# A change to a kernel

A Trainium2 kernel in raw Bass. Each change is traced through the code before it is run; then its result is given, and at the end why.

## The inputs

From the reference program:

~~~python
D_MODEL = 1024
BATCH = 1
SEQ = 256
DEPTH = 2
CONF_WIDTH = 512
CONF_KERNEL = 31
SSM_D_INNER = 1024
SSM_HEADDIM = 64
SSM_HEADS = SSM_D_INNER // SSM_HEADDIM
SSM_GROUPS = 2
SSM_STATE = 128
SSM_CONV = 4
SSM_CHUNK = 128
SSM_XBC = SSM_D_INNER + 2 * SSM_GROUPS * SSM_STATE
ATTN_HEADS = 8
ATTN_HEAD_DIM = 64
ATTN_WIDTH = ATTN_HEADS * ATTN_HEAD_DIM
MOBA_BLOCK = 256
MOBA_TOPK = 3
MOBA_Q_CHUNK = 64
FFN_DENSE = 2816
N_EXPERTS = 8
MOE_TOPK = 2
FFN_EXPERT = 3584
N_BRANCHES = 3
EPS = 1e-6
IN_SPLITS = (2 * CONF_WIDTH, SSM_D_INNER, SSM_XBC, SSM_HEADS, 3 * ATTN_WIDTH, N_BRANCHES * D_MODEL)
IN_WIDTH = 2 * CONF_WIDTH + SSM_D_INNER + SSM_XBC + SSM_HEADS + 3 * ATTN_WIDTH + N_BRANCHES * D_MODEL
kernel_name = 'hybrid_conformer_ssd_moba_moe_block'
~~~

The reference program's inputs, by name, type and shape:

~~~text
x: float32 [1, 256, 1024]
c: float32 [1, 1024]
norm1_w: float32 [2, 1024]
norm2_w: float32 [2, 1024]
ada_w: float32 [2, 1024, 6144]
ada_b: float32 [2, 6144]
w_in: float32 [2, 1024, 8208]
conf_conv_w: float32 [2, 31, 512]
conf_conv_b: float32 [2, 512]
conf_ln_w: float32 [2, 512]
conf_ln_b: float32 [2, 512]
conf_out: float32 [2, 512, 1024]
ssm_conv_w: float32 [2, 4, 1536]
ssm_conv_b: float32 [2, 1536]
ssm_dt_bias: float32 [2, 16]
ssm_A_log: float32 [2, 16]
ssm_D: float32 [2, 16]
ssm_norm_w: float32 [2, 1024]
ssm_out: float32 [2, 1024, 1024]
attn_out: float32 [2, 512, 1024]
mix_out: float32 [2, 1024, 1024]
ffn_w_gate: float32 [1, 1024, 2816]
ffn_w_up: float32 [1, 1024, 2816]
ffn_w_down: float32 [1, 2816, 1024]
moe_router_w: float32 [1, 1024, 8]
moe_router_b: float32 [1, 8]
moe_w_gate: float32 [1, 8, 1024, 3584]
moe_w_up: float32 [1, 8, 1024, 3584]
moe_w_down: float32 [1, 8, 3584, 1024]
final_norm_w: float32 [1024]
~~~

## The kernel

This version passes the check below. Parts that the changes do not touch are left out, as marked.

~~~python
import concourse.bass as bass
from concourse import mybir
from contextlib import ExitStack
P = 128
D_MODEL, SEQ, DEPTH = 1024, 256, 2
KT = D_MODEL // P
TT = SEQ // P
CONF_WIDTH, CONF_TAPS = 512, 31
CT = CONF_WIDTH // P
HEADS_S, GROUPS = 16, 2
DI = 1024
XT = 12
SSM_TAPS = 4
HEADS_A, DH = 8, 64
IN_WIDTH = 8208
DT_COL = 3584
FFN_DENSE, FFN_EXPERT, EXPERTS = 2816, 3584, 8
# ... lines 18 to 23 left out
ADA_CHUNKS = 24
# ... lines 25 to 29 left out
HALF, QUARTER = 64, 32
# ... lines 31 to 50 left out
    plan, last, fills, nxt = {}, {}, [0] * SLOTS, 0
# ... lines 52 to 58 left out
        last[slot] = key
# ... lines 60 to 68 left out
def trunk(nc, x_cols, c_cols, par_cols, ada_units, dense_units, moe_units, out):
    fp32, i32 = mybir.dt.float32, mybir.dt.int32
    ALU, ACT, AX = mybir.AluOpType, mybir.ActivationFunctionType, mybir.AxisListType
    ds = bass.ds
    ORDER, PLAN, LAST, FILLS = ring_plan()
    UNIT, AT = expert_units()
    ctx = ExitStack()
    with ctx:
        def sb(name, shape, dt=fp32):
            return ctx.enter_context(nc.sbuf_tensor(name, shape, dt))
        def sem(name):
            return ctx.enter_context(nc.semaphore(name))
        ring = sb("ring", [P, SLOTS, 2048])
        proj = sb("proj", [P, 64, SEQ])
        aring = sb("aring", [P, ADA_SLOTS, 2048])
        xT = sb("xT", [P, KT, SEQ])
        hT = sb("hT", [P, KT, SEQ])
        sq = sb("sq", [P, KT, SEQ])
        xc = sb("xc", [P, XT, SEQ])
# ... lines 88 to 93 left out
        heads = sb("heads", [P, 1536])
        cbm = sb("cbm", [P, GROUPS, TT, P])
        ident = sb("ident", [P, P])
        ones = sb("ones", [P, P])
        triu = sb("triu", [P, P])
        striu = sb("striu", [P, P])
        amask = sb("amask", [P, 384])
        slot_f = sb("slot_f", [P, SEQ])
# ... lines 102 to 107 stand in the diff
        rs = sb("rs", [P, 3, SEQ])
        dts = sb("dts", [P, 5, TT, HEADS_S])
# ... lines 110 to 117 stand in the diff
        ps = ctx.enter_context(nc.psum_tensor("ps", [P, 8, 512], fp32))
        at, views = 0, {}
# ... lines 120 to 133 left out
        merged = hT
        hm = proj[:, 0:4, :].rearrange("p (b j) n -> p b j n", b=2)
        sil = proj[:, 4:6, :]
# ... lines 137 to 149 stand in the diff
                 + [proj[:, 48:56, :].rearrange("p a n -> p (a n)"), proj[:, 56:64, :].rearrange("p a n -> p (a n)"),
                    xc[:, 0:8, :].rearrange("p a n -> p (a n)"), misc[:, :], sq[:, :, :].rearrange("p a n -> p (a n)")])
# ... lines 152 to 170 left out
        rt = cdec[:, :, :].rearrange("p a b -> p (a b)")[:, 0:20 * TT * EXPERTS].rearrange(
            "p (i t e) -> p i t e", t=TT, e=EXPERTS)
        swap = heads[:, SEQ:2 * SEQ]
        OTHERS = EXPERTS - 1
# ... lines 175 to 180 stand in the diff
        unit_s = sem("expert_unit_consumed")
        esil_s = sem("expert_silu")
# ... lines 183 to 191 left out
        cst_s = sem("consts_made")
# ... lines 193 to 207 left out
        stk_s = sem("stacked_identity_made")
# ... lines 209 to 272 left out
        htm_s = sem("h_tm_ready")
# ... lines 274 to 276 left out
        rx_s = sem("router_exp")
        cum_s = sem("slots_mm")
# ... lines 279 to 284 stand in the diff
        gu_s = sem("gate_up_mm")
        sil_s = sem("silu_ready")
        hm_s = sem("h_mid_ready")
        dn_s = sem("down_mm")
        ye_s = sem("y_evacuated")
# ... lines 290 to 296 left out
        CF0 = 2
        def released(key):
            kind, l, a = key
# ... lines 300 to 349 left out
        def by_rows(eng, count, body):
            with eng.If(count <= HALF):
                body(HALF)
            with eng.Else():
                with eng.If(count <= P):
                    body(P)
                with eng.Else():
                    body(SEQ)
                eng.nop()
# ... lines 359 to 361 left out
        def expert_loop(eng, expert, between=None):
            def on(regs):
                return nc.snap(regs, engines=own, min_val=0, max_val=SEQ)
            own = [eng.engine]
            tag = f"experts_{eng.engine.name}"
            index, now, past = (nc.alloc_registers(f"{tag}_{what}", engines=own) for what in ("index", "now", "past"))
            nc.regs_mov(index, 0)
            nc.regs_mov(now, eng.value_load(cnt[0:1, 1:2], min_val=0, max_val=SEQ))
            nc.regs_mov(past, 0)
            tail, head, end = f"{tag}_tail", f"{tag}_head", f"{tag}_end"
            eng.br(head)
            places, to_form = {}, {}
            if between is not None:
                with nc.body(tail, valid_engines=own):
                    following = nc.snap(index, engines=own, min_val=1, max_val=EXPERTS - 1)
                    coming = on(now)
                    def place(size):
# ... lines 379 to 389 stand in the diff
                    to_form[SIZES[i + 1]] = eng.br_cond(count > SIZES[i], f"{tag}_{SIZES[i + 1]}",
                                                        f"{tag}_over_{SIZES[i - 1]}" if i else f"{tag}_{SIZES[0]}")
            for size, at in places.items():
                to_form[size].branch_hint(at)
# ... lines 394 to 400 stand in the diff
                    eng.br_lt(index, EXPERTS, on_true=tail if between is not None else head,
                              on_false=f"{tag}_{n}_last").branch_hint(ahead)
                with nc.body(f"{tag}_{n}_last", valid_engines=own):
                    eng.br(end)
            nc.switch_bb(end)
        @block.sync
        def _(sp):
            for i, a in enumerate(ADA_ORDER):
                sp.dma_start(ada_first[i], ada_units[a]).then_inc(afirst[i], 16)
                if i == 1:
                    sp.dma_start(xT[:, :, :], x_cols.rearrange("p (k n) -> p k n", k=KT)).then_inc(x_in_s, 16)
            for i, key in enumerate(ORDER):
                slot, _, before = PLAN[key]
                if before is not None:
                    sp.wait_ge(*released(before))
# ... lines 416 to 508 left out
        def _(pe):
# ... lines 510 to 639 left out
            for l in range(DEPTH):
# ... lines 641 to 778 left out
                if l == 0:
# ... lines 780 to 798 left out
                    pe.wait_ge(ye_s, 1)
                    pe.wait_ge(ared_s, ADA_CHUNKS - ADA_FIRST // 2)
                    for m in range(KT):
                        pe.wait_ge(cf_s, m + 1)
# ... lines 803 to 805 left out
                        last.then_inc(c_s, 1)
# ... lines 807 to 809 left out
            for t in range(TT):
                for m in range(KT):
                    last = nc.tensor.transpose(ps[:, 3 + 2 * t + m // 4, (m % 4) * P:(m % 4 + 1) * P],
                                               hT[:, m, t * P:(t + 1) * P], ident[:, :])
                last.then_inc(htr_s, 1)
                if t == 0:
# ... lines 816 to 867 stand in the diff
                        for t0, rows in blocks:
# ... lines 869 to 894 left out
                    def down_rows(g):
                        pe.wait_ge(ehte_s, S0 + g + 1)
                        for h in range(2):
                            w = rows1(arrived(("d", g, h)))
                            for t0, rows in blocks:
                                for i in range(2):
# ... lines 901 to 903 left out
                                    for c in range(max(2, P // rows)):
                                        dst, cols = y_bank(0, t0, rows, c)
# ... lines 906 to 908 left out
                    gate(0)
# ... lines 910 to 924 stand in the diff
                def quarter_rows(n):
                    def product(kind, g, bank):
# ... lines 927 to 949 left out
                    def down_quarter(g):
                        pe.wait_ge(ehte_s, S0 + g + 1)
                        for h in range(2):
                            w = rows1(arrived(("d", g, h)))
                            for i in range(2):
                                for c in range(2):
                                    r0 = n * (2 * c + i)
# ... lines 957 to 960 left out
                    pe.wait_ge(stk_s, 1)
                    gate(0)
# ... lines 963 to 977 stand in the diff
                def weights_stationary(n):
# ... lines 979 to 993 left out
                    def down_wide(g):
                        pe.wait_ge(whm_s, L0 + 4 * g + 4)
                        for h in range(2):
                            w = rows1(arrived(("d", g, h)))
                            for t, (t0, rows) in enumerate(token_blocks(n)):
                                for i in range(2):
                                    j = 2 * h + i
                                    for c in range(max(2, P // rows)):
                                        dst, cols = y_bank(t, t0, rows, c)
# ... lines 1003 to 1005 left out
                    for g in range(GE):
                        for j in range(4):
# ... lines 1008 to 1043 stand in the diff
                for t in range(TT):
                    last = nc.tensor.transpose(ps[:, 4 + 2 * (m // 4) + t, (m % 4) * P:(m % 4 + 1) * P],
                                               hT[:, m, t * P:(t + 1) * P], ident[:, :])
# ... lines 1047 to 1049 left out
        def _(act):
            a_ = nc.scalar.activation
            def norm_squares(ni):
                for i in range(KT // 2):
                    if ni == 0:
                        act.wait_ge(x_in_s, 16)
                    elif ni % 2:
                        act.wait_ge(mg_s, 8 * (ni - 1) + 12 + i + 1)
# ... lines 1058 to 1064 stand in the diff
            act.wait_ge(c_in_s, 16)
            a_(ccol[:, :], craw, ACT.Silu).then_inc(ccol_s, 1)
            act.wait_ge(cz_s, 1)
            a_(czero[:, :, 0:1].rearrange("p k n -> p (k n)"), craw, ACT.Silu).then_inc(ccol_s, 1)
            def ada_evac(q):
# ... lines 1070 to 1072 left out
                a_(asum[:, q % 2, :], ps[:, 3 + q, :], ACT.Copy).then_inc(aev_s, 1)
# ... lines 1074 to 1100 left out
            for l in range(DEPTH):
# ... lines 1102 to 1146 left out
                for i in range(12):
# ... lines 1148 to 1161 left out
                    if 1 <= i <= 4:
                        for h in (2 * i - 2, 2 * i - 1):
                            act.wait_ge(ptr_s, HEADS_A * l + h + 1)
                            a_(pT[:, h % 2, :], ps[:, 5 + h % 2, 0:384], ACT.Copy).then_inc(pte_s, 1)
                    if i == 4:
                        for g in range(GROUPS):
                            act.wait_ge(stt_s, 2 * l + g + 1)
                            a_(prev[:, g, :], ps[:, 5 + g, :], ACT.Copy).then_inc(prev_s, 1)
# ... lines 1170 to 1174 left out
                for g in range(GROUPS):
                    act.wait_ge(yz_s, 4 * l + 2 * g + 2)
                    a_(ysq[:, 4 * g:4 * g + 4, :], proj[:, Z + 4 * g:Z + 4 * g + 4, :], ACT.Square).then_inc(gsq_s, 1)
# ... lines 1178 to 1187 left out
            for t in range(TT):
                act.wait_ge(htr_s, t + 1)
                for hf in range(2):
                    last = a_(h_tm[:, t, hf * 512:(hf + 1) * 512], ps[:, 3 + 2 * t + hf, :], ACT.Copy)
# ... lines 1192 to 1199 stand in the diff
                    if g >= 2:
                        act.wait_ge(ehm_s, S0 + g - 1)
                    a_(silx[:, g % 2, 0:width], ps[:, 0, 0:width], ACT.Silu).then_inc(esil_s, 1)
                def rows_h_T(g, width):
# ... lines 1204 to 1206 left out
                    a_(hmt[:, g % 2, 0:width], ps[:, 4 + g % 2, 0:width], ACT.Copy).then_inc(ehte_s, 1)
                def part_copy(g):
# ... lines 1209 to 1211 left out
                    a_(silx[:, g % 2, :], ps[:, 0, :], ACT.Copy).then_inc(esil_s, 1)
# ... lines 1213 to 1215 left out
                if n == QUARTER:
                    part_copy(0)
                    for g in range(1, GE):
                        part_copy(g)
                        quarter_silu(g - 1)
                        if g == 1:
                            after = count_after(act, e)
                    quarter_silu(GE - 1)
                    act.sem_inc(wsil_s, 4 * GE)
                elif n <= P:
                    width = 4 * n
# ... lines 1227 to 1235 left out
                else:
                    for g in range(GE):
# ... lines 1238 to 1245 left out
                        if g == 1:
                            after = count_after(act, e)
                    act.sem_inc(esil_s, GE)
                    act.sem_inc(ehte_s, GE)
                    act.sem_inc(qsil_s, GE)
                act.wait_ge(unit_s, E0 + UNITS)
                if n <= HALF:
                    a_(ysb[:, 0, 0:512], ps[:, 2, :], ACT.Copy).then_inc(ye_s, 1)
# ... lines 1254 to 1258 left out
            for m in range(KT):
                act.wait_ge(nx_s, KT * 2 * DEPTH + m + 1)
                a_(hT[:, m, :], sq[:, m, :], ACT.Copy, scale=pcol[:, 0, R_FN + m:R_FN + m + 1]).then_inc(h_s, 1)
            for q in range(2 * TT):
                act.wait_ge(fin_s, q + 1)
                a_(o_tm[:, q % 2, (q // 2) * 512:(q // 2 + 1) * 512], ps[:, 4 + q, :], ACT.Copy).then_inc(o_s, 1)
        @block.vector
        def _(dve):
            v = nc.vector
            steps = [0]
            def then_wait(ins):
                steps[0] += 1
                ins.then_inc(vst, 1)
# ... lines 1272 to 1285 stand in the diff
                dve.wait_ge(atr_s, (ADA_CHUNKS * l + 2 * q - ADA_FIRST) // 2 + 1)
                v.tensor_reduce(dst[:, 4 * q:4 * q + 4],
                                ps[:, ada_bank(l, q), :].rearrange("p (a b) -> p a b", a=4),
                                AX.X, ALU.add).then_inc(ared_s, 1)
            def modulation_bias(l, q0, q1, src):
                dve.wait_ge(ared_s, (ADA_CHUNKS * l + 2 * q1 - ADA_FIRST) // 2)
                c0, c1 = 4 * q0, 4 * q1
                then_wait(v.tensor_tensor(modc[:, c0:c1], src[:, c0:c1], pcol[:, l, R_ADA + c0:R_ADA + c1], ALU.add))
# ... lines 1294 to 1300 left out
            def factor(l, part):
                s0, w0 = (8, R_N1) if part == 0 else (32, R_N2)
                then_wait(v.scalar_tensor_tensor(acolw[:, part, :], modc[:, s0:s0 + KT], 1.0,
# ... lines 1304 to 1307 left out
            def rms_inverse(ni):
                dve.wait_ge(st_s, ni + 1)
                v.tensor_scalar(rs[:, 0, :], ps[:, 2, 0:SEQ], 1.0 / D_MODEL, EPS, ALU.mult, ALU.add).then_inc(var_s, 1)
# ... lines 1311 to 1367 left out
            for l in range(DEPTH):
# ... lines 1369 to 1498 left out
                if l == 0:
# ... lines 1500 to 1509 left out
                    for m in range(KT):
                        dve.wait_ge(c_s, m + 1)
                        v.scalar_tensor_tensor(xT[:, m, :], ps[:, 6 + m % 2, 0:SEQ], modc[:, 40 + m:41 + m], xT[:, m, :],
                                               ALU.mult, ALU.add).then_inc(cf_s, 1)
                    dve.wait_ge(cf_s, CF0 + KT)
# ... lines 1515 to 1520 stand in the diff
            logits = R[0]
            for pick, (m_, mask_) in enumerate(((2, 10), (3, 11))):
                then_wait(v.tensor_reduce(rt[:, m_, :, 0:1], logits, AX.X, ALU.max))
# ... lines 1524 to 1560 stand in the diff
                then_wait(v.tensor_tensor(order_m, weight.unsqueeze(1).broadcast_to(square),
                                          weight.unsqueeze(2).broadcast_to(square), ALU.is_gt))
                then_wait(v.tensor_reduce(rank, order_m, AX.X, ALU.add))
            def places():
                then_wait(v.tensor_scalar(place, rank, -2.0, 2.0 * OTHERS - 1.0, ALU.mult, ALU.add))
                then_wait(v.scalar_tensor_tensor(place, rank, 2.0, place, ALU.mult, ALU.min))
                then_wait(v.tensor_tensor(order_m, slot_f[:, 0:OTHERS].unsqueeze(2).broadcast_to(square),
                                          place.unsqueeze(1).broadcast_to(square), ALU.is_equal))
# ... lines 1569 to 1627 stand in the diff
                    for g in range(GE):
                        dve.wait_ge(esil_s, S0 + g + 1)
                        dve.wait_ge(unit_s, E0 + AT["u", g, 1] + 1)
                        if g >= 2:
# ... lines 1632 to 1644 stand in the diff
                    def part_copy(g):
                        dve.wait_ge(unit_s, E0 + AT["u", g, 1] + 1)
# ... lines 1647 to 1655 left out
                    part_copy(0)
# ... lines 1657 to 1670 stand in the diff
                    for g in range(GE):
                        for j in range(4):
                            dve.wait_ge(wsil_s, L0 + 4 * g + j + 1)
                            if g >= 2 and j == 0:
# ... lines 1675 to 1700 stand in the diff
def column_units(w, width):
    k, n = w.shape
    return w.reshape(k // P, P, n // width, width).transpose(2, 1, 0, 3).reshape(n // width, P, k // P * width)
# ... lines 1704 to 1728 left out
    def rows(v):
        return np.broadcast_to(v, (P,) + v.shape)
# ... lines 1731 to 1768 left out
~~~

## The check

Each version is built for the chip and then run in the instruction-level simulator with its race detector on. The run must end, and the outputs must be finite and agree with the reference within bounds. A version can fail by a data race, a semaphore race, a deadlock, NaN or inf, wrong values, a read of memory that it has not written, or a refusal by the build. The simulator fills memory that was never written with NaN and refuses most reads of bytes that still belong to an earlier tile.

## Change 1, to the kernel above

~~~diff
--- before.py
+++ after.py
@@ -102,6 +102,12 @@
         par = sb("par", [P, sum(n for _, n in COLUMNS)])
         ccol = sb("ccol", [P, KT])
         stk = sb("stk", [P, QUARTER])
+        stk2 = sb("stk2", [P, HALF])
+        row_of = sb("row_of", [P, 4])
+        slot_of_row = sb("slot_of_row", [P, 4, EXPERTS])
+        token_slot = sb("token_slot", [P, 2, TT])
+        token_gate = sb("token_gate", [P, 2, TT])
+        first_slot = sb("first_slot", [1, EXPERTS], i32)
         modc = sb("modc", [P, 48])
         modn = sb("modn", [P, 48])
         acolw = sb("acolw", [P, 2, KT])
@@ -110,8 +116,6 @@
         acum = sb("acum", [P, TT, HEADS_S])
         dec = sb("dec", [P, 2, HEADS_S])
         smx = sb("smx", [P, 2, 4, 2])
-        key9 = sb("key9", [P, TT, EXPERTS + 1])
-        gate9 = sb("gate9", [P, TT, EXPERTS + 1])
         cntf = sb("cntf", [1, EXPERTS + 2])
         cnt = sb("cnt", [1, EXPERTS + 2], i32)
         turn = sb("turn", [1, EXPERTS], i32)
@@ -137,13 +141,16 @@
         hmx = proj[:, 0:8, :].rearrange("p (b j) n -> p b j n", b=2)
         hmt = proj[:, 0:8, :].rearrange("p (b j) n -> p b (j n)", b=2)
         ysb = proj[:, 8:16, :].rearrange("p (t a) n -> p t (a n)", t=TT)
-        xg = proj[:, 16:24, :]
-        h_tm = proj[:, 24:32, :].rearrange("p (t a) n -> p t (a n)", t=TT)
-        p_m = proj[:, 32:34, :]
-        pg_m = proj[:, 34:36, :]
+        xg = hT
+        h_tm = proj[:, 0:8, :].rearrange("p (t a) n -> p t (a n)", t=TT)
+        xg_all = proj[:, 16:36, :].rearrange("p a n -> p (a n)").rearrange("p (k n) -> p k n", k=KT)
         pgT = proj[:, 36:38, :]
         silx = proj[:, 38:42, :].rearrange("p (b j) n -> p b (j n)", b=2)
         hst = proj[:, 42:46, :].rearrange("p (b j) n -> p b (j n)", b=2)
+        p_all = proj[:, 38:42, :].rearrange("p (t a) n -> p t (a n)", t=TT)
+        slots = proj[:, 42:44, :].rearrange("p a n -> p (a n)")
+        slot_rows = proj[:, 46:48, :]
+        gate_rows = cbm.rearrange("p g t n -> p (g t n)").rearrange("p (a n) -> p a n", a=2)
         o_tm = proj[:, 24:32, :].rearrange("p (t a) n -> p t (a n)", t=TT)
         eslot = ([aring[:, i, :] for i in range(ADA_SLOTS)] + [extra[:, :]]
                  + [ring[:, i, :] for i in range(SLOTS)]
@@ -175,6 +182,7 @@
         order_m = swap[:, 0:OTHERS * OTHERS].rearrange("p (a b) -> p a b", a=OTHERS)
         order_t = swap[:, 64:64 + TT * OTHERS * OTHERS].rearrange("p (t a b) -> p t a b", t=TT, a=OTHERS)
         order_c = swap[:, 192:256].rearrange("p (a b) -> p a b", a=8)
+        picks = heads[:, 2 * SEQ:4 * SEQ].rearrange("p (a n) -> p a n", a=2)
         gr = xc[:, 0:6, :].rearrange("p (a b) n -> p a b n", a=3)
         full = [sem(f"ring_full{s}") for s in range(SLOTS)]
         efull = [sem(f"expert_slot_full{s}") for s in range(EXP_SLOTS)]
@@ -279,6 +287,11 @@
         rk_s = sem("slots_ready")
         ord_s = sem("expert_order_ready")
         p_s = sem("gather_matrix")
+        xg_s = sem("expert_tokens_ready")
+        row_s = sem("token_rows_mm")
+        rows_s = sem("token_rows_ready")
+        gate1_s = sem("token_gates_ready")
+        pk_s = sem("scatter_picks")
         pg_s = sem("scatter_matrix")
         c_s = sem("aux_bank_mm")
         cf_s = sem("aux_bank_free")
@@ -379,11 +392,11 @@
                         if size != SIZES[0]:
                             places[size] = eng.mark_branch_hint_location()
                     by_size(eng, coming, place)
-                    between(following, coming)
+                    between(following, coming, on(past))
                     eng.br(head)
             with nc.body(head, valid_engines=own):
                 e = nc.snap(index, engines=own, min_val=0, max_val=EXPERTS - 1)
-                count, before = on(now), on(past)
+                count = on(now)
                 to_form[SIZES[-1]] = eng.br_cond(count > SIZES[-2], f"{tag}_{SIZES[-1]}", f"{tag}_over_{SIZES[-3]}")
             for i in range(len(SIZES) - 3, -1, -1):
                 with nc.body(f"{tag}_over_{SIZES[i]}", valid_engines=own):
@@ -394,7 +407,7 @@
             for n in SIZES:
                 with nc.body(f"{tag}_{n}", valid_engines=own):
                     ahead = eng.mark_branch_hint_location()
-                    after = expert(n, e, before)
+                    after = expert(n, e)
                     nc.regs_mov(past, count)
                     nc.regs_mov(now, after)
                     nc.regs_add(index, index, 1)
@@ -816,52 +829,66 @@
                     narrow_sums(DEPTH, EXPERTS).then_inc(lg_s, 1)
             pe.wait_ge(mk_s, 1)
             mask = rt[:, 12, :, :]
-            mm(ps[:, 1, 0:8], striu[:, :], mask[:, 0, :], start=True, stop=True)
-            mm(ps[:, 1, 8:16], ones[:, :], mask[:, 0, :], start=True, stop=False)
-            mm(ps[:, 1, 8:16], striu[:, :], mask[:, 1, :], start=False, stop=True)
-            mm(ps[:, 1, 16:24], ones[:, :], mask[:, 0, :], start=True, stop=False)
-            mm(ps[:, 1, 16:24], ones[:, :], mask[:, 1, :], start=False, stop=True).then_inc(cum_s, 1)
-            C_BASE, PER = KT, 1 + 2 * KT
-            def gather(free_at, n):
-                for m in range(KT):
-                    pe.wait_ge(cf_s, free_at + m)
+            below = rt[:, 13, :, :]
+            def token_sums(c0, terms):
+                for i, (weights, values) in enumerate(terms):
+                    last = mm(ps[:, 1, c0:c0 + EXPERTS], weights[:, :], values, start=(i == 0), stop=(i == len(terms) - 1))
+                return last
+            lower = [(ones, below[:, t, :]) for t in range(TT)]
+            token_sums(0, lower + [(striu, mask[:, 0, :])])
+            token_sums(8, lower + [(ones, mask[:, 0, :]), (striu, mask[:, 1, :])])
+            token_sums(16, lower)
+            token_sums(24, [(ones, mask[:, t, :]) for t in range(TT)]).then_inc(cum_s, 1)
+            C1, PER = 2 * KT, KT
+            pe.wait_ge(htm_s, TT)
+            for m in range(KT):
+                if m >= 2:
+                    pe.wait_ge(cf_s, CF0 + KT + m - 1)
+                for t in range(TT):
+                    pe.wait_ge(p_s, t + 1)
+                    last = mm(ps[:, 6 + m % 2, :], h_tm[:, t, m * P:(m + 1) * P], p_all[:, t, :],
+                              start=(t == 0), stop=(t == TT - 1))
+                last.then_inc(c_s, 1)
+            for values, bank in ((token_slot, 3), (token_gate, 2)):
+                if bank == 2:
+                    pe.wait_ge(gate1_s, 1)
+                for pick in range(2):
                     for t in range(TT):
-                        last = mm(ps[:, 6 + (m + 1) % 2, 0:n], h_tm[:, t, m * P:(m + 1) * P], p_m[:, t, 0:n],
-                                  start=(t == 0), stop=(t == TT - 1))
-                    last.then_inc(c_s, 1)
-            pe.wait_ge(htm_s, TT)
-            pe.wait_ge(p_s, 1)
-            gather(CF0 + C_BASE - 1, SEQ)
-            pe.wait_ge(rk_s, 2)
-            C1 = C_BASE + KT
-            def scatter(n, step, free_at):
-                pe.wait_ge(cf_s, free_at + 2 * step)
-                for c in range(2):
-                    m = step + 4 * c
-                    if n == HALF:
-                        r0 = HALF * c
-                        mm(ps[:, 6 + c, 0:SEQ], ysb[r0:r0 + HALF, 0, step * P:(step + 1) * P], pgT[r0:r0 + HALF, 0, :],
-                           start=True, stop=True).then_inc(c_s, 1)
-                        continue
-                    for st in range(n // P):
-                        last = mm(ps[:, 6 + c, 0:SEQ], ysb[:, st, m * P:(m + 1) * P], pgT[:, st, :],
-                                  start=(st == 0), stop=(st == n // P - 1))
-                    last.then_inc(c_s, 1)
-            def gather_next(following, count):
-                pe.wait_ge(p_s, following + 1)
-                with pe.If(count <= P):
-                    gather(following * PER + CF0 + C1 + KT - PER, P)
-                with pe.Else():
-                    gather(following * PER + CF0 + C1 + KT - PER, SEQ)
-            def expert(n, e, before):
+                        c0 = (TT * pick + t) * P
+                        last = mm(ps[:, bank, c0:c0 + P], values[:, pick, t:t + 1].broadcast_to([P, P]), ident[:, :],
+                                  start=True, stop=True)
+                last.then_inc(row_s, 1)
+            pe.wait_ge(rk_s, 1)
+            def scatter(n):
+                for step in range(4):
+                    for c in range(2):
+                        m = step + 4 * c
+                        dst = ps[:, 4 + 2 * (step // 2) + c, (step % 2) * SEQ:(step % 2 + 1) * SEQ]
+                        if n == HALF:
+                            r0 = HALF * c
+                            mm(dst, ysb[r0:r0 + HALF, 0, step * P:(step + 1) * P], pgT[r0:r0 + HALF, 0, :],
+                               start=True, stop=True).then_inc(c_s, 1)
+                            continue
+                        for st in range(n // P):
+                            last = mm(dst, ysb[:, st, m * P:(m + 1) * P], pgT[:, st, :],
+                                      start=(st == 0), stop=(st == n // P - 1))
+                        last.then_inc(c_s, 1)
+            def scatter_done(following, coming, done):
+                pe.wait_ge(pg_s, 2 * following)
+                pe.wait_ge(cf_s, following * PER + CF0 + C1 - PER)
+                pe.wait_ge(ye_s, following + 1)
+                by_rows(pe, done, scatter)
+            def expert(n, e):
                 E0, S0, W0, L0 = e * UNITS, e * GE, e * (3 * GE), e * (4 * GE)
                 def arrived(key):
                     u = AT[key]
                     pe.wait_ge(efull[u % EXP_SLOTS], e * (16 * (UNITS // EXP_SLOTS)) + 16 * (u // EXP_SLOTS + 1))
                     return u
+                def banks_merged():
+                    pe.wait_ge(cf_s, e * PER + CF0 + C1 - 4)
                 def tokens_ready(kind, g, h):
                     if kind == "g" and g == 0:
-                        pe.wait_ge(cf_s, e * PER + CF0 + C1 - 4 * (1 - h))
+                        pe.wait_ge(xg_s, e * KT + 4 * (h + 1))
                 def rows_stationary(n):
                     blocks, width = token_blocks(n), 4 * n
                     def product(kind, g, bank):
@@ -910,15 +937,14 @@
                     up(0)
                     for g in range(1, GE):
                         gate(g)
+                        if g == 1:
+                            banks_merged()
                         h_transpose(g - 1)
                         up(g)
                         if g == 1:
                             after = count_after(pe, e)
-                        if 1 <= g <= 4:
-                            scatter_before(g - 1)
                         down_rows(g - 1)
                     h_transpose(GE - 1)
-                    prepare(n)
                     down_rows(GE - 1)
                     pe.sem_inc(wgu_s, 3 * GE)
                     return after
@@ -963,15 +989,14 @@
                     up(0)
                     for g in range(1, GE):
                         gate(g)
+                        if g == 1:
+                            banks_merged()
                         sum_and_turn(g - 1)
                         up(g)
                         if g == 1:
                             after = count_after(pe, e)
-                        if 1 <= g <= 4:
-                            scatter_before(g - 1)
                         down_quarter(g - 1)
                     sum_and_turn(GE - 1)
-                    prepare(n)
                     down_quarter(GE - 1)
                     pe.sem_inc(wgu_s, 3 * GE)
                     return after
@@ -1008,36 +1033,18 @@
                             tile(g, j)
                         if g == 1:
                             after = count_after(pe, e)
-                        if 1 <= g <= 4:
-                            scatter_before(g - 1)
+                            banks_merged()
                         if g:
                             down_wide(g - 1)
-                    prepare(n)
                     down_wide(GE - 1)
                     pe.sem_inc(eht_s, GE)
                     return after
-                def scatter_before(step):
-                    pe.wait_ge(ye_s, e + 1)
-                    by_rows(pe, before, lambda rows: scatter(rows, step, e * PER + CF0 + C1))
-                def prepare(n):
-                    slot_tiles = (n + P - 1) // P
-                    pe.wait_ge(pg_s, e + 1)
-                    pe.wait_ge(cf_s, e * PER + CF0 + C1 + KT)
-                    for st in range(slot_tiles):
-                        for t in range(TT):
-                            last = nc.tensor.transpose(ps[:, 6, st * SEQ + t * P:st * SEQ + (t + 1) * P],
-                                                       pg_m[:, t, st * P:(st + 1) * P], ident[:, :])
-                    last.then_inc(c_s, 1)
                 if n == QUARTER:
                     return quarter_rows(n)
                 return rows_stationary(n) if n <= P else weights_stationary(n)
-            expert_loop(pe, expert, gather_next)
+            expert_loop(pe, expert, scatter_done)
             last_count = pe.value_load(cnt[0:1, EXPERTS:EXPERTS + 1], min_val=0, max_val=SEQ)
-            pe.wait_ge(ye_s, EXPERTS + 1)
-            def scatter_last(rows):
-                for step in range(4):
-                    scatter(rows, step, PER * EXPERTS + CF0 + C1 - KT)
-            by_rows(pe, last_count, scatter_last)
+            scatter_done(EXPERTS, None, last_count)
             norm_sums(2 * DEPTH)
             for m in range(KT):
                 pe.wait_ge(h_s, 2 * DEPTH * KT + m + 1)
@@ -1058,7 +1065,7 @@
                     elif ni == 2:
                         act.wait_ge(cf_s, CF0 + 2 * i + 2)
                     else:
-                        act.wait_ge(cf_s, CF0 + KT + (1 + 2 * KT) * EXPERTS + 2 * i + 2)
+                        act.wait_ge(cf_s, CF0 + 2 * KT + KT * (EXPERTS - 1) + 2 * i + 2)
                     tiles = slice(i, i + 5, 4) if ni == 2 * DEPTH else slice(2 * i, 2 * i + 2)
                     a_(sq[:, tiles, :], xT[:, tiles, :], ACT.Square).then_inc(sq_s, 1)
             act.dma_start(craw, c_cols[:, :]).then_inc(c_in_s, 16)
@@ -1192,8 +1199,14 @@
                 last.then_inc(htm_s, 1)
             act.wait_ge(re_s, 1)
             a_(rt[:, 8, :, 1:2], rt[:, 8, :, 0:1], ACT.Exp).then_inc(rx_s, 1)
-            act.wait_ge(rk_s, 2)
-            def expert(n, e, before):
+            for m in range(KT):
+                act.wait_ge(cf_s, CF0 + KT + m + 1)
+                a_(xg[:, m, :], xg_all[:, m, 0:SEQ], ACT.Copy).then_inc(xg_s, 1)
+            for i, (rows, bank) in enumerate(((slot_rows, 3), (gate_rows, 2))):
+                act.wait_ge(row_s, i + 1)
+                a_(rows, ps[:, bank, :].rearrange("p (a b) -> p a b", a=2), ACT.Copy).then_inc(rows_s, 1)
+            act.wait_ge(rk_s, 1)
+            def expert(n, e):
                 E0, S0, W0, L0 = e * UNITS, e * GE, e * (3 * GE), e * (4 * GE)
                 def rows_silu(g, width):
                     act.wait_ge(unit_s, E0 + AT["g", g, 1] + 1)
@@ -1272,14 +1285,20 @@
                 dve.wait_ge(vst, steps[0])
             for s, n in ((ev_s, 2), (cv_s, CV0), (hm_s, HM0), (dn_s, DN0), (cf_s, CF0)):
                 dve.sem_inc(s, n)
-            v.memset(key9[:, :, EXPERTS:EXPERTS + 1], -1.0)
-            v.memset(gate9[:, :, EXPERTS:EXPERTS + 1], 0.0)
             then_wait(v.memset(cntf[:, :], 0.0))
             v.memset(czero[:, :, :], 0.0).then_inc(cz_s, 1)
             dve.wait_ge(cst_s, 1)
             then_wait(v.tensor_tensor(stk[:, :], ident[:, 0:QUARTER], ident[:, QUARTER:2 * QUARTER], ALU.add))
             then_wait(v.tensor_tensor(stk[:, :], stk[:, :], ident[:, 2 * QUARTER:3 * QUARTER], ALU.add))
+            v.tensor_tensor(stk2[:, :], ident[:, 0:HALF], ident[:, HALF:P], ALU.add)
             v.tensor_tensor(stk[:, :], stk[:, :], ident[:, 3 * QUARTER:P], ALU.add).then_inc(stk_s, 1)
+            dve.wait_ge(stk_s, 1)
+            dve.wait_ge(cst_s, 6)
+            for i, turned in enumerate((stk[:, :], stk2[:, :], ident[:, :])):
+                width = turned.shape[-1]
+                then_wait(v.tensor_tensor(xc[:, 8, 0:width], turned, slot_f[:, 0:width], ALU.mult))
+                then_wait(v.tensor_reduce(row_of[:, i:i + 1], xc[:, 8, 0:width], AX.X, ALU.add))
+            v.tensor_scalar(row_of[:, 3:4], row_of[:, 2:3], float(P), None, ALU.add)
             def bc(ap, n):
                 return ap.unsqueeze(1).broadcast_to([P, n, ap.shape[-1]])
             def ada_reduce(l, q, dst):
@@ -1515,6 +1534,9 @@
                     modulation_bias(1, 0, ADA_CHUNKS // 2, modn)
             R = [rt[:, i, :, :] for i in range(20)]
             narrow_copy(DEPTH)
+            v.memset(xg_all[:, :, 2 * SEQ:], 0.0)
+            v.tensor_copy(slots[:, 0:SEQ], slot_f[:, :])
+            v.tensor_scalar(slots[:, SEQ:2 * SEQ], slot_f[:, :], float(SEQ), None, ALU.add)
             dve.wait_ge(lg_s, 1)
             then_wait(v.tensor_tensor(R[0], ps[:, 2, 0:16].rearrange("p (a b) -> p a b", a=2), bc(rb[:, :], TT), ALU.add))
             then_wait(v.tensor_scalar(R[1], bc(slot_f[:, 0:EXPERTS], TT), -1.0, float(EXPERTS), ALU.mult, ALU.add))
@@ -1524,37 +1546,37 @@
                 then_wait(v.tensor_tensor(R[4], logits, rt[:, m_, :, 0:1].broadcast_to([P, TT, EXPERTS]), ALU.is_equal))
                 then_wait(v.tensor_tensor(R[5], R[4], R[1], ALU.mult))
                 then_wait(v.tensor_reduce(rt[:, 6, :, 0:1], R[5], AX.X, ALU.max))
+                v.tensor_tensor(R[16 + pick], rt[:, 6, :, 0:1].broadcast_to([P, TT, EXPERTS]), R[1], ALU.is_gt)
                 then_wait(v.tensor_tensor(R[mask_], R[1], rt[:, 6, :, 0:1].broadcast_to([P, TT, EXPERTS]), ALU.is_equal))
                 if pick == 0:
                     then_wait(v.scalar_tensor_tensor(R[7], R[10], NEG, logits, ALU.mult, ALU.add))
                     logits = R[7]
+            v.tensor_tensor(R[13], R[16], R[17], ALU.add)
             v.tensor_tensor(R[12], R[10], R[11], ALU.add).then_inc(mk_s, 1)
             v.tensor_tensor(rt[:, 8, :, 0:1], rt[:, 3, :, 0:1], rt[:, 2, :, 0:1], ALU.subtract).then_inc(re_s, 1)
             dve.wait_ge(cum_s, 1)
-            v.tensor_copy(cntf[0:1, 1:2], ps[0:1, 1, 16:17])
-            v.tensor_copy(order_c[:, 0, :], ps[:, 1, 16:24])
-            then_wait(v.scalar_tensor_tensor(R[15], ps[:, 1, 0:16].rearrange("p (a b) -> p a b", a=2), 1.0, R[12],
-                                             ALU.add, ALU.mult))
+            then_wait(v.tensor_tensor(rt[:, 18:20, :, :], rt[:, 10:12, :, :],
+                                      ps[:, 1, 0:16].rearrange("p (a b) -> p a b", a=TT).unsqueeze(1).broadcast_to(
+                                          [P, 2, TT, EXPERTS]), ALU.mult))
+            then_wait(v.tensor_reduce(token_slot[:, :, :], rt[:, 18:20, :, :], AX.X, ALU.add))
+            for t in range(TT):
+                last = v.tensor_scalar(p_all[:, t, :], slots, token_slot[:, 0, t:t + 1], None, ALU.is_equal)
+            then_wait(last)
+            for t in range(TT):
+                v.scalar_tensor_tensor(p_all[:, t, :], slots, token_slot[:, 1, t:t + 1], p_all[:, t, :],
+                                       ALU.is_equal, ALU.add).then_inc(p_s, 1)
+            v.tensor_copy(order_c[:, 0, :], ps[:, 1, 24:32])
+            v.tensor_copy(order_c[:, 7, :], ps[:, 1, 16:24])
+            then_wait(v.tensor_copy(cntf[0:1, 1:2], ps[0:1, 1, 24:25]))
             v.tensor_copy(cnt[:, :], cntf[:, :]).then_inc(rk_s, 1)
-            then_wait(v.tensor_scalar(R[16], R[15], -1.0, None, ALU.add))
-            v.tensor_copy(key9[:, :, 0:1], rt[:, 16, :, 0:1]).then_inc(rk_s, 1)
-            dve.wait_ge(rk_s, 2)
-            for t in range(TT):
-                last = v.tensor_scalar(p_m[:, t, :], slot_f[:, :], key9[:, t, 0:1], None, ALU.is_equal)
-            last.then_inc(p_s, 1)
-            v.memset(pgT[:, :, :], 0.0)
             weight = order_c[:, 1, 1:EXPERTS]
             square = [P, OTHERS, OTHERS]
             rank, place = order_c[:, 2, 0:OTHERS], order_c[:, 3, 0:OTHERS]
             def gates():
                 dve.wait_ge(rx_s, 1)
                 then_wait(v.tensor_scalar(rt[:, 8, :, 2:3], rt[:, 8, :, 1:2], 1.0, None, ALU.add))
-                then_wait(v.reciprocal(rt[:, 8, :, 3:4], rt[:, 8, :, 2:3]))
-                then_wait(v.tensor_tensor(rt[:, 8, :, 4:5], rt[:, 8, :, 1:2], rt[:, 8, :, 3:4], ALU.mult))
-                then_wait(v.tensor_tensor(R[13], R[10], rt[:, 8, :, 3:4].broadcast_to([P, TT, EXPERTS]), ALU.mult))
-                then_wait(v.tensor_tensor(R[14], R[11], rt[:, 8, :, 4:5].broadcast_to([P, TT, EXPERTS]), ALU.mult))
-                then_wait(v.tensor_tensor(R[17], R[13], R[14], ALU.add))
-                v.tensor_copy(gate9[:, :, 0:1], rt[:, 17, :, 0:1])
+                then_wait(v.reciprocal(token_gate[:, 0, :], rt[:, 8, :, 2]))
+                v.tensor_tensor(token_gate[:, 1, :], rt[:, 8, :, 1], token_gate[:, 0, :], ALU.mult).then_inc(gate1_s, 1)
             def ranks():
                 then_wait(v.scalar_tensor_tensor(order_c[:, 1, :], order_c[:, 0, :], float(EXPERTS), slot_f[:, 0:EXPERTS],
                                                  ALU.mult, ALU.subtract))
@@ -1569,59 +1591,64 @@
             def placed(values, dst):
                 then_wait(v.tensor_tensor(order_t[:, 0, :, :], order_m, values.unsqueeze(1).broadcast_to(square), ALU.mult))
                 then_wait(v.tensor_reduce(dst, order_t[:, 0, :, :], AX.X, ALU.add))
-            def placed_tokens(values, dst):
-                squares = [P, TT, OTHERS, OTHERS]
-                then_wait(v.tensor_tensor(order_t, order_m.unsqueeze(1).broadcast_to(squares),
-                                          values.unsqueeze(2).broadcast_to(squares), ALU.mult))
-                then_wait(v.tensor_reduce(dst, order_t, AX.X, ALU.add))
             def counts():
-                placed(order_c[:, 0, 1:EXPERTS], order_c[:, 4, 0:OTHERS])
-                v.tensor_copy(cnt[0:1, 2:EXPERTS + 1], order_c[0:1, 4, 0:OTHERS])
+                v.tensor_copy(order_c[:, 4, 0:1], order_c[:, 0, 0:1])
+                placed(order_c[:, 0, 1:EXPERTS], order_c[:, 4, 1:EXPERTS])
+                dve.wait_ge(rk_s, 1)
+                v.tensor_copy(cnt[0:1, 2:EXPERTS + 1], order_c[0:1, 4, 1:EXPERTS])
             def turns():
                 placed(slot_f[:, 1:EXPERTS], order_c[:, 5, 1:EXPERTS])
                 then_wait(v.memset(order_c[:, 5, 0:1], 0.0))
                 v.tensor_copy(turn[:, :], order_c[0:1, 5, :]).then_inc(ord_s, 1)
-            def keys():
-                placed_tokens(rt[:, 16, :, 1:EXPERTS], key9[:, :, 1:EXPERTS])
-            def expert_gates():
-                placed_tokens(rt[:, 17, :, 1:EXPERTS], gate9[:, :, 1:EXPERTS])
-            steps_between = (ranks, places, counts, turns, gates, keys, expert_gates)
+            def first_slots():
+                v.tensor_copy(order_c[:, 6, 0:1], order_c[:, 7, 0:1])
+                placed(order_c[:, 7, 1:EXPERTS], order_c[:, 6, 1:EXPERTS])
+                v.tensor_copy(first_slot[:, :], order_c[0:1, 6, :])
+            def rows():
+                table = [P, 4, EXPERTS]
+                here = row_of[:, :].unsqueeze(2).broadcast_to(table)
+                v.tensor_tensor(order_t[:, 0:1, :, :].rearrange("p t a b -> p (t a b)")[:, 0:4 * EXPERTS].rearrange(
+                    "p (a b) -> p a b", a=4), order_c[:, 4, :].unsqueeze(1).broadcast_to(table), here, ALU.is_gt)
+                then_wait(v.scalar_tensor_tensor(slot_of_row[:, :, :], order_c[:, 6, :].unsqueeze(1).broadcast_to(table),
+                                                 1.0, here, ALU.add, ALU.add))
+                then_wait(v.tensor_tensor(slot_of_row[:, :, :], slot_of_row[:, :, :], order_t[:, 0:1, :, :].rearrange(
+                    "p t a b -> p (t a b)")[:, 0:4 * EXPERTS].rearrange("p (a b) -> p a b", a=4), ALU.mult))
+                then_wait(v.tensor_scalar(slot_of_row[:, :, :], slot_of_row[:, :, :], -1.0, None, ALU.add))
+            steps_between = (gates, ranks, places, counts, turns, first_slots, rows)
             for m in range(KT):
                 dve.wait_ge(c_s, KT + m + 1)
-                v.tensor_copy(xg[:, m, :], ps[:, 6 + (m + 1) % 2, 0:SEQ]).then_inc(cf_s, 1)
+                v.tensor_copy(xg_all[:, m, 0:2 * SEQ], ps[:, 6 + m % 2, :]).then_inc(cf_s, 1)
                 if m < KT - 1:
                     steps_between[m]()
             dve.wait_ge(ord_s, 1)
-            C1, PER = 2 * KT, 1 + 2 * KT
+            C1, PER = 2 * KT, KT
             def merge(step, products):
                 for c in range(2):
                     m = step + 4 * c
                     dve.wait_ge(c_s, products + 2 * step + c + 1)
-                    v.scalar_tensor_tensor(xT[:, m, :], ps[:, 6 + c, 0:SEQ], modc[:, 40 + m:41 + m],
+                    v.scalar_tensor_tensor(xT[:, m, :], ps[:, 4 + 2 * (step // 2) + c, (step % 2) * SEQ:(step % 2 + 1) * SEQ],
+                                           modc[:, 40 + m:41 + m],
                                            xT[:, m, :], ALU.mult, ALU.add).then_inc(cf_s, 1)
-            def gathered_next(following, count):
+            def merged_next(following, coming, done):
                 def tokens(width):
-                    for m in range(KT):
-                        dve.wait_ge(c_s, following * PER + C1 + KT + 2 + m - PER)
-                        v.tensor_copy(xg[:, m, 0:width], ps[:, 6 + (m + 1) % 2, 0:width]).then_inc(cf_s, 1)
-                with dve.If(count <= P):
-                    tokens(P)
-                with dve.Else():
-                    tokens(SEQ)
-            def expert(n, e, before):
-                def matrices():
-                    for t in range(TT):
-                        v.tensor_scalar(p_m[:, t, :], slot_f[:, :], key9[:, t, ds(e + 1, 1)], None, ALU.is_equal)
-                        if n <= HALF:
-                            last = v.tensor_scalar(pg_m[:, t, 0:P].rearrange("p (a b) -> p a b", b=n),
-                                                   bc(slot_f[:, 0:n], P // n), key9[:, t, ds(e, 1)],
-                                                   gate9[:, t, ds(e, 1)], ALU.is_equal, ALU.mult)
-                            continue
-                        last = v.tensor_scalar(pg_m[:, t, :], slot_f[:, :], key9[:, t, ds(e, 1)], gate9[:, t, ds(e, 1)],
-                                               ALU.is_equal, ALU.mult)
-                    last.then_inc(pg_s, 1)
-                    dve.wait_ge(pg_s, e + 1)
-                    dve.sem_inc(p_s, 1)
+                    first = dve.value_load(first_slot[0:1, ds(following, 1)], min_val=0, max_val=5 * P - width)
+                    v.tensor_copy(xg[:, :, 0:width], xg_all[:, :, ds(first, width)]).then_inc(xg_s, KT)
+                by_rows(dve, coming, tokens)
+                for step in range(4):
+                    merge(step, following * PER + (C1 - PER))
+            def expert(n, e):
+                def matrix():
+                    kind = {QUARTER: 0, HALF: 1}.get(n, 2)
+                    tiles = (n + P - 1) // P
+                    for st in range(tiles):
+                        v.scalar_tensor_tensor(picks, slot_rows, slot_of_row[:, kind + st, ds(e, 1)], gate_rows,
+                                               ALU.is_equal, ALU.mult).then_inc(pk_s, 1)
+                        dve.wait_ge(pk_s, 2 * e + st + 1)
+                        v.tensor_tensor(pgT[:, st, :], picks[:, 0, :], picks[:, 1, :], ALU.add).then_inc(pg_s, 1)
+                        dve.wait_ge(pg_s, 2 * e + st + 1)
+                    if tiles == 1:
+                        dve.sem_inc(pk_s, 1)
+                        dve.sem_inc(pg_s, 1)
                 E0, S0, L0 = e * UNITS, e * GE, e * (4 * GE)
                 def rows_hidden(n):
                     width = 4 * n
@@ -1632,13 +1659,11 @@
                             dve.wait_ge(eht_s, S0 + g - 1)
                         v.tensor_tensor(hst[:, g % 2, 0:width], silx[:, g % 2, 0:width], ps[:, 1, 0:width],
                                         ALU.mult).then_inc(ehm_s, 1)
-                        if 1 <= g <= 4:
-                            merge(g - 1, e * PER + C1)
                         if g == 1:
                             after = count_after(dve, e)
                         if g == 2:
-                            matrices()
-                    prepared(n)
+                            dve.wait_ge(rows_s, 2)
+                            matrix()
                     dve.sem_inc(whm_s, 4 * GE)
                     return after
                 def quarter_hidden(n):
@@ -1657,14 +1682,12 @@
                     for g in range(1, GE):
                         hidden(g - 1)
                         part_copy(g)
-                        if 1 <= g <= 4:
-                            merge(g - 1, e * PER + C1)
                         if g == 1:
                             after = count_after(dve, e)
                         if g == 2:
-                            matrices()
+                            dve.wait_ge(rows_s, 2)
+                            matrix()
                     hidden(GE - 1)
-                    prepared(n)
                     dve.sem_inc(whm_s, 4 * GE)
                     return after
                 def wide_hidden(n):
@@ -1675,26 +1698,19 @@
                                 dve.wait_ge(unit_s, E0 + AT["d", g - 2, 1] + 1)
                             v.tensor_tensor(hmx[:, g % 2, j, 0:n], silx[:, j % 2, 0:n], ps[:, j % 2, SEQ:SEQ + n],
                                             ALU.mult).then_inc(whm_s, 1)
-                        if 1 <= g <= 4:
-                            merge(g - 1, e * PER + C1)
                         if g == 1:
                             after = count_after(dve, e)
                         if g == 2:
-                            matrices()
-                    prepared(n)
+                            dve.wait_ge(rows_s, 2)
+                            matrix()
                     dve.sem_inc(ehm_s, GE)
                     return after
-                def prepared(n):
-                    dve.wait_ge(c_s, e * PER + C1 + KT + 1)
-                    st = (n + P - 1) // P
-                    v.tensor_copy(pgT[:, 0:st, :],
-                                  ps[:, 6, 0:st * SEQ].rearrange("p (a b) -> p a b", a=st)).then_inc(cf_s, 1)
                 if n == QUARTER:
                     return quarter_hidden(n)
                 return rows_hidden(n) if n <= P else wide_hidden(n)
-            expert_loop(dve, expert, gathered_next)
+            expert_loop(dve, expert, merged_next)
             for step in range(4):
-                merge(step, PER * EXPERTS + C1 - KT)
+                merge(step, PER * (EXPERTS - 1) + C1)
             dve.wait_ge(cf_s, CF0 + C1 + PER * EXPERTS)
             rms(2 * DEPTH)
 _INS = ['x_cols', 'c_cols', 'par_cols', 'ada_units', 'dense_units', 'moe_units']
~~~

### Trace

1. The hunks in order.
 - New SBUF tensors: `stk2`, `row_of`, `slot_of_row`, `token_slot`, `token_gate`, `first_slot`. `key9` and `gate9` go.
 - Aliases: `xg = hT`, `h_tm` on proj 0:8, `xg_all` on 16:36, `p_all` on 38:42, `slots` on 42:44, `slot_rows` on 46:48, `gate_rows` on cbm, `picks` on heads 512:1024.
 - Semaphores `xg_s`, `row_s`, `rows_s`, `gate1_s`, `pk_s` are added.
 - `expert_loop` passes `past` to `between`.
 - PE: token sums in bank 1, one gather in banks 6/7, row products in banks 3/2, scatter in banks 4 to 7, `banks_merged`.
 - ACT: copies to `xg` and to the row tables; the final-norm wait changes.
 - DVE: `row_of`, slots, tables, `merged_next`, `matrix`.

2. Index arithmetic. `R[1]` is 8-e, so `R6 > R[1]` marks experts above the pick. `lower` therefore gives the number of assignments to lower experts. Columns 0:16 give global slots 0 to 511, 16:24 first slots and 24:32 counts. Each accumulation group closes before the next `start`, so clearing the bank's bits harms none. `rt[:, 18:20]` stays within its 20 entries. The sums are right.

3. Can a dynamic slice leave `xg_all`? Its 20*256 = 5120 elements are 8 rows of 640. Width 256 needs a count of at least 129, hence first <= 383 against a maximum of 384. Width 128 gives first <= 447 and width 64 gives <= 512, both in bounds. Columns 512:640 are zeroed by `v.memset(xg_all[:, :, 2 * SEQ:], 0.0)`, and 0:512 come from the eight copies. No unwritten byte is read.

4. Gather. Bank 6 was read by ACT for `h_tm`, and `pe.wait_ge(htm_s, TT)` closes that. The dense use of 6/7 is closed by `p_s`, which DVE raises after its `cf_s` wait. At m=2 PE waits for cf_s = CF0+KT+1, the copy of m=0; at m=7 for CF0+KT+6, the copy of m=5. Each is the previous use of its bank. ACT fills `xg[m]` after CF0+KT+m+1, later than the PE reads of `hT`. `p_all` and `silx` share bytes, but ACT reaches `silx` only after all eight gathers.

5. Row tables. The stationary operand `values[...].broadcast_to([P, P])` against `ident` puts values[j] in every output row. Bank 3 is free after `htm_s`. Bank 2 waits for `gate1_s`, after DVE's logits read. ACT copies both before its first silu, so PE's expert output in bank 2 comes later. DVE waits `rows_s` 2 before `matrix`.

6. Is `row_of` right for the replicated forms? `stk` times `slot_f` sums to p mod 32, `stk2` to p mod 64, `ident` to p, and column 3 adds 128. `matrix` picks kinds 0, 1, 2 and 2+st. In `rows()` the value is (first+1+row)*mask-1, so absent rows get -1 and match nothing. Each reduction and its input are separated by `then_wait`. `order_c` row 7 ends at element 255 of `swap`, and `order_t` ends at 161, below `order_c` at 192. This closes.

7. Counts for the experts. The gather ends with c_s = 16 and cf_s = CF0+16. Expert 0's scatter raises c_s to 24; `merged_next(1)` waits 1*8+8+1 = 17 up to 24. Expert 7 is merged after the loop from 72+1 to 80, matching the final cf_s = CF0+80. Norm squares wait CF0+74, 76, 78 and 80, paired with tiles i and i+4. `pg_s` gains two per expert in both size cases: for one tile, `sem_inc` follows the wait on the first. `ye_s` at `following + 1` counts the dense 1 as before. No wait lacks its increment.

8. Can DVE overwrite `xg` while PE still reads it for expert e? In the printed rows form, DVE's last product waits `unit_s` for the last up unit, so the gate and up reads are over. The quarter form's last `part_copy` waits on the same unit. The wide form's deciding PE lines are left out, but its last DVE product follows the final tile's silu. `xg_s` goes 8 by ACT, then 8 per DVE copy, and PE waits e*8+4 and e*8+8. The increment of KT from one Vector instruction differs from the usual 1; the Trainium skill's overview says compute semaphores go by 1, yet no printed builder check settles it.

9. Does `pgT` survive until scatter is done? DVE writes it at g == 2 of expert e, after `merged_next` waited for all eight products of e-1. It survives.

10. Scatter's banks. `dst = ps[:, 4 + 2 * (step // 2) + c, (step % 2) * SEQ:...]`: step 0 goes to banks 4 and 5, columns 0:256; step 1 to banks 4 and 5, columns 256:512; steps 2 and 3 likewise to 6 and 7. Inside the loop there is no wait; the only waits are ahead of it in `scatter_done`. The removed code had `pe.wait_ge(cf_s, free_at + 2 * step)` before each pair.

11. What does DVE do meanwhile? With following = 1, step 0, c = 0, it waits for c_s >= 17 and reads `ps[:, 4, 0:256]`. PE raised 17 at its first product and goes on: the second in bank 5 (18), the third in bank 4, columns 256:512 (19). Nothing makes the third wait for the read, whose cf_s increment PE needs only at `banks_merged` in the next expert. Both touch all four quadrants of bank 4. The columns differ, so the bytes do not overlap.

12. Does disjointness save it? The Trainium skill's PSUM page says a TensorE write and a VectorE read of one bank and quadrant collide even at disjoint columns, and asks for guarding by bank. The same pair recurs in bank 5, then in 6 and 7 for steps 2/3, and in the last scatter. PE often starts after DVE's `xg` copy, since it waits for `ye_s`, so DVE is ready and overlap is likely.

13. Start of reuse of banks 4/5: `banks_merged` waits CF0+C1+8e-4, four merges of the preceding expert, hence both halves of 4 and 5, before the first transpose or wide down product. Scatter itself waits for all earlier merges. Those edges hold.

14. Weighing: slots, tables, counters and aliases agree. The one unordered pair is step 1's product into bank 4 or 5 against step 0's merge from it, with the matching pair in 6/7. A detector that tracks banks would be expected to report it at the first scatter; one that tracks only bytes would not. The forecast is a PSUM bank conflict, with real doubt on that point.

Verdict before the run: it fails with a data race (chance of passing: 46 in 100).

### Result

The version failed with a data race.

~~~text
PsumBankConflict: PSUM bank conflict (core 0): DVE READ(ps) and the earlier PE WRITE(ps) both use PSUM bank 4, partitions 0-31, and nothing orders them: the earlier instruction is PE instruction #2738 and engine DVE is only synchronized with PE instructions through #2736.
Prior Instruction I-4252 :  PE Matmult out=[dt.float32@ps_set+2304:[[4096, 128], [1, 256]]] in=[dt.float32@proj_set+9216:[[16384, 64], [1, 256]], dt.float32@proj_set+2176:[[16384, 64], [1, 128]]] start_tensor_calc=True stop_tensor_calc=True tile_size=(64, 128) tile_position=(0, 0)  update:S[aux_bank_mm]++1
Current Instruction I-10830 : DVE TensorScalarPtr wait:S[aux_bank_mm]>=R[DVE_tmp_10827] out=[dt.float32@xT_set:[[2048, 128], [1, 256]]] in=[dt.float32@ps_set+2048:[[4096, 128], [1, 256]], dt.float32@modc_set+40:[[48, 128], [1, 1]], dt.float32@xT_set:[[2048, 128], [1, 256]]] op0=AluOpType.mult reverse0=False op1=AluOpType.add reverse1=False apply_transpose=False is_tensor_scalar_addr=False is_scalar_tensor_tensor=True is_tensor_tensor_scan=False negate_second_output=False  update:S[aux_bank_free]++1
~~~

## Trying a fix

Steps 10 to 12 found this: the PE write at `ps_set+2304` is step 1's product in bank 4, columns 256:512; the DVE read at `ps_set+2048` is step 0's merge. DVE is synchronized through #2736, the first product, not #2738. `merge` must wait for its bank's second product.

~~~diff
--- before.py
+++ after.py
@@ -1626,5 +1626,5 @@
                 for c in range(2):
                     m = step + 4 * c
-                    dve.wait_ge(c_s, products + 2 * step + c + 1)
+                    dve.wait_ge(c_s, products + 4 * (step // 2) + c + 3)
                     v.scalar_tensor_tensor(xT[:, m, :], ps[:, 4 + 2 * (step // 2) + c, (step % 2) * SEQ:(step % 2 + 1) * SEQ],
                                            modc[:, 40 + m:41 + m],
~~~

Banks 4 and 5 are read only after products 3 and 4, banks 6 and 7 only after 7 and 8. `scatter` has no wait inside, so no cycle arises, and the last merge still waits for all eight. Bank reuse keeps its `cf_s` edges and every count stays. The same line covers the last scatter. What remains is a second fault behind this one, in the later experts' `xg` or the left-out lines. Chance of passing: 86 in 100.

The patched version passed the check.

The pass confirms that, in the simulator, ordering each bank's first merge after the bank's second product is enough; the patched version was not run on a chip. The patch cures the fault and leaves the change whole. It gives up the overlap of a bank's first merge with the products up to that bank's second. The forecast's worry about `xg` and the left-out lines did not come true in this check. The order could also be made on the writer's side, by a `cf_s` wait in `scatter` before the second product into a bank, as the removed code had; that was not tried.

## Why change 1 failed

The rule that decides the case is in the message and on the Trainium skill's PSUM page: a TensorE write and a VectorE read of one bank and quadrant need an order even at disjoint columns. Before the change each product of a step had a bank to itself, and `pe.wait_ge(cf_s, free_at + 2 * step)` held the next pair back until the earlier merges were done. By that page a chip would be harmed too when they overlap, with `PSUM_COLLISION` and wrong read data; not run on a chip.

The trace in hindsight. Steps 10 to 12 decided it, and they hold. The result settles step 14's doubt: the detector tracks banks as well as bytes. The pass of the patched version also settles, for the check only, step 8's doubt about `then_inc(xg_s, KT)`. Step 12's "PE often starts after DVE's `xg` copy" was a guess about timing and was not needed. Step 8's wide form rested on left-out PE lines. The matching pair in banks 6 and 7, which step 12 names, is covered by the same repair.

To carry over. When several matmul products are packed into one PSUM bank, check that each read by another engine is ordered against every product written to the same bank and quadrant, whatever the columns: either the read waits for the product, or the product waits for the read.
